# A change to a kernel

A Trainium2 kernel in raw Bass. Each change is traced through the code before it is run; then its result is given, and at the end why.

## The inputs

From the reference program:

~~~python
D_MODEL = 1024
BATCH = 1
SEQ = 256
DEPTH = 2
N_MEM = 256
D_MIX = D_MODEL
CONV_HEADS = 4
CONV_DIM = D_MIX // 4
CONV_WIDTH = 3
REC_HEADS = 4
REC_DIM = D_MIX // 2
REC_HEAD_DIM = REC_DIM // REC_HEADS
REC_EXPAND = 128
REC_FDIM = REC_HEADS * REC_EXPAND
CHUNK = 64
POOL_DIM = D_MIX - CONV_DIM - REC_DIM
POOL_WINDOWS = (2, 4, 8, 16)
POOL_GROUP = POOL_DIM // len(POOL_WINDOWS)
D_IN = 3 * CONV_DIM + 2 * REC_FDIM + 2 * REC_DIM + POOL_DIM
CA_HEADS = 4
CA_HEAD_DIM = D_MODEL // CA_HEADS
D_FF = 2816
ALPHA = (2.0 * DEPTH) ** 0.25
BETA = (8.0 * DEPTH) ** -0.25
LN_EPS = 1e-5
RMS_EPS = 1e-6
GRID_W = 64
CTX_LEN = 256
N_MIXERS = 2
N_HEADS = 8
N_KV_HEADS = 2
HEAD_DIM = D_MODEL // N_HEADS
KV_REP = N_HEADS // N_KV_HEADS
QKV_DIM = (N_HEADS + 2 * N_KV_HEADS) * HEAD_DIM
Q_BLOCK = 128
WINDOW = 128
ROPE_THETA = 10000.0
NEG_INF = -1e30
N_WINDOW_LAYERS = DEPTH // N_MIXERS
PEER_HEADS = 8
PEER_TOPK = 16
N_KEYS = 128
N_EXPERTS = N_KEYS * N_KEYS
PEER_QDIM = 256
def setup_inputs(seed=0):
    out = dict(first_inputs(seed))
    for name, value in second_inputs(seed + 1).items():
        if name != "x":
            out[name + "_2"] = value
    return out
def setup_inputs(seed=0):
    import zlib
    import numpy as np
    out = dict(_drawn_inputs(seed))
    spreads = {}
    factors = {'rec_norm_g': 8.0,
     'pool_scale': 7.025,
     'norm1_gain_2': 8.0,
     'norm2_gain_2': 4.326,
     'q_norm_gain_2': 8.0,
     'k_norm_gain_2': 8.0,
     'attn_sinks_2': 8.0}
    for name, (base, spread) in spreads.items():
        noise = np.random.default_rng([zlib.crc32(name.encode()), seed]).standard_normal(out[name].shape)
        drawn = base * np.exp(spread * noise) if base else spread * noise
        out[name] = __import__('jax').numpy.asarray(drawn.astype(out[name].dtype))
    for name, factor in factors.items():
        out[name] = (out[name] * factor).astype(out[name].dtype)
    return out
~~~

## The kernel

This version passes the check below. Parts that the changes do not touch are left out, as marked.

~~~python
from contextlib import ExitStack, contextmanager
import numpy as np
import concourse.bass as bass
from concourse import mybir
F32 = mybir.dt.float32
BF16 = mybir.dt.bfloat16
U32 = mybir.dt.uint32
U8 = mybir.dt.uint8
ALU = mybir.AluOpType
ACT = mybir.ActivationFunctionType
AX = mybir.AxisListType.X
P = 128
D = 1024
KT = D // P
T = 256
NB = T // P
L = 2
FT = 2816 // P
ALPHA = (2.0 * L) ** 0.25
LN_EPS = 1e-5
RMS_EPS = 1e-6
CHUNK = 64
REC_H = 4
CA_H = 4
CA_SCALE = 256.0 ** -0.5
HEADS = 8
GROUPS = 2
REP = HEADS // GROUPS
SCALE = 128.0 ** -0.5
N_KEYS = 128
N_EXPERTS = N_KEYS * N_KEYS
PEER_H = 8
TOPK = 16
SLOTS = PEER_H * TOPK
LOWEST = -3.0e38
NEG = -1e30
WR = 4
MIX_CHUNKS = 64
ADA_CHUNKS, QKV_CHUNKS, WO_CHUNKS, PQ_CHUNKS = 48, 12, 8, 16
# ... lines 40 to 46 stand in the diff
LAYER_1 = FIRST_ADA + SECOND_CHUNKS
GR = 8
FT_STEP = 4
# ... lines 50 to 56 stand in the diff
N_PAIRS = NB * SLOTS
PEER_PARTS = ((0, 0, 1, (0,) * 15, 0),
              (0, 1, 2, (1, 0, 1, 0, 1) + (0, 1, 0, 1, 0) + (1, 0, 1, 0, 0), 0),
              (0, 2, 4, (1,) * 15, 7),
              (0, 4, 8, (3, 2, 2, 3, 2) + (2, 2, 2, 3, 2) + (2, 2, 3, 2, 2), 22),
              (1, 0, 4, (2,) * 13 + (1,) * 2, 90),
              (1, 4, 8, (3,) * 15, 118))
LAG = 4
FEW = 8
QUERY_PARTS = (0, 2), (2, 4), (4, 8), (8, 12), (12, 16)
QUERY_BANKS = 0, 1, 0, 1, 0
SCORE_AT = 0, 512, 0, 1024, 1536
LAST_PART = len(QUERY_PARTS) - 1
AHEAD_CHUNKS = QUERY_PARTS[LAST_PART][0]
LAST_QUERIES, PART_SCORES, PART_TAKES = (0, 1, 2, 3), (0, 5), ((0, 1), (5, 6))
ATT_SCORES, ATT_MAX, ATT_OVER = (8, 14, 20, 26), (13, 19, 25, 31), (15, 21, 27, 33)
ATT_PV, ATT_OUT = (19, 25, 31, 37), (23, 29, 35, 41)
WO_SLOTS = tuple(42 + 4 * i // 3 for i in range(WO_CHUNKS))
B1_ADD, B1_MEAN, B1_STD, B1_NORM = 56, 57, 61, 62
PQ_SLOTS = tuple(63 + 4 * i // 3 for i in range(PQ_CHUNKS))
B1_TM, B1_SCORES = 63 + LAG, (84, 90)
BLOCK_CHUNKS = WO_CHUNKS + PQ_CHUNKS
KEPT_WO = 1, 3, 5, 7
KEPT_PQ = (1, 3, 5, 7, 9, 11, 13), (0, 2, 4, 6, 7, 9, 11, 13, 14)
LAST_WRING = 2
# ... lines 82 to 94 left out
HEAD_SLOTS = GR
# ... lines 96 to 103 left out
CONSTS = dict(ident=128, mean_d=128, rot=128, cos=256, sin=256, iota=16, rcount=512, restart=256)
# ... lines 105 to 112 left out
AHEAD = dict(chunk_done=WR, gate_done=2, up_done=2, down_done=2, row_used=GR, h_done=1, z_done=1, hidden_done=1)
class Lane:
    def __init__(self, eng, refills=()):
        self.eng, self.refills, self.loops, self.count = eng, refills, [], {}
# ... lines 117 to 126 left out
    def next(self, sem, by=1):
        self.skip(sem, by)
        return self.now(sem)
    def adds(self, sem, by=1):
# ... lines 131 to 143 left out
def program(nc, a, out):
    with ExitStack() as ctx:
        def sems(names):
            return [ctx.enter_context(nc.semaphore(n)) for n in names.split()]
        (consts_in, window_in, vecs_in, first_in, x_mem_masks_in, ctx_in, subk_in) = sems(
            "consts_in window_in vecs_in first_in x_mem_masks_in ctx_in subk_in")
# ... lines 150 to 166 left out
        (c_silu, c_rows_in, c_rows_silu, ada_used, ada_taken, ada_done, mods_done, gains_done, early_part_done) = sems(
            "c_silu c_rows_in c_rows_silu ada_used ada_taken ada_done mods_done gains_done early_part_done")
# ... lines 169 to 185 left out
        rows_in = sems(" ".join(f"rows_{s}" for s in range(GR)))
# ... lines 187 to 192 left out
        ada_in = sems(" ".join(f"ada_in_{s}" for s in range(GR)))
# ... lines 194 to 205 left out
        x_t = view(sb("x_t", KT * T), 0, KT, T)
        mem_tile = sb("mem_t", KT * T)
        mem_t = view(mem_tile, 0, KT, T)
        window = view(mem_tile, 0, NB, T)
# ... lines 210 to 212 left out
        rows = view(ring, 0, GR, D)
        fw = view(ring, GR * D, 2, 3, D)
# ... lines 215 to 219 left out
        cc, n_consts = columns(CONSTS)
        fc, n_first = columns(FIRST)
        sc_, n_second = columns(SECOND)
        consts = sb("consts", n_consts + 2 * P)
        masks_u32 = consts[:, n_consts:n_consts + 2 * P].bitcast(U32)
        masks = consts[:, n_consts:n_consts + 2 * P].bitcast(U8).rearrange("p (i t) -> p i t", t=P)
# ... lines 226 to 234 left out
        idx_now = view(sb("idx_now", 2 * GR, U32), 0, 2, GR)
# ... lines 236 to 239 left out
        c_rows = fw[:, 0, 0:2, :]
        ada_unread = fw[:, 1, 0, :]
# ... lines 242 to 250 left out
        def const(name, *dims):
            at, n = cc[name]
            return view(consts, at, *(dims or (n,)))
        ident, mean_d, rot = const("ident"), const("mean_d"), const("rot")
# ... lines 255 to 314 left out
        cand2 = view(arena, 12800, PEER_H, TOPK * TOPK)
        onehot = [arena[:, at:at + D].bitcast(BF16).rearrange("p (h k a) -> p h k a", k=TOPK, a=TOPK)
                  for at in (8192, 12800)]
        pscore2 = view(arena, 14848, 2 * PEER_H, N_KEYS)
        ada_row = [view(arena, at, 512) for at in (16896, 18532)]
        mod_row = view(arena, 6144, 512)
        row_acc = view(arena, 6656, 512)
        mod_tm = view(mem_tile, 7 * T, P)
        mod_rows = nc.dram_tensor("mod_rows", (2, ADA_CHUNKS * P), F32, kind="Internal").ap()
        ps_a = ctx.enter_context(nc.psum_tensor("ps_a", [P, 2048], F32))
        ps_b = ctx.enter_context(nc.psum_tensor("ps_b", [P, 1024], F32))
        ps_c = ctx.enter_context(nc.psum_tensor("ps_c", [P, 512], F32))
        ps_d = ctx.enter_context(nc.psum_tensor("ps_d", [P, 512], F32))
        acc_t = view(ps_a, 0, KT, T)
        spare_list = view(arena, 12416, 1, P)
        whole_places = [[place] for place in (
            h2[:, :, LAST_BLOCK], h_tm[:, 1, :].rearrange("p (k c) -> p k c", c=P), view(arena, 17920, KT, P),
            view(arena, 9216, KT, P), view(arena, 13824, KT, P), view(arena, 15872, KT, P), view(mem_tile, 3 * T, KT, P),
            view(consts, cc["rcount"][0], KT, P), view(vec_tile, 0, KT, P), view(arena, 16896, KT, P))]
        kept_places = [
            whole_places + [[view(mem_tile, 0, 4, P), view(mem_tile, 15 * P, 1, P), spare_list, gates[:, 1:2, :],
                             idx[:, 1:2, :].bitcast(F32)]],
            whole_places + [[view(consts, cc["rot"][0], 5, P), view(mem_tile, 14 * P, 2, P), spare_list]] + [
                [ctx_t.rearrange("p k t -> p (k t)")[:, i * D:(i + 1) * D].rearrange("p (k c) -> p k c", c=P)]
                for i in range(2)]]
# ... lines 340 to 345 stand in the diff
                if k < part.shape[1]:
                    return part[:, k, :]
                k -= part.shape[1]
        def query_place(l, i):
            return (l * N_PAIRS + 1 + i) % PAIRS
        block = ctx.enter_context(nc.Block())
        @block.sync
        def _(eng):
            sp = Lane(eng, ("chunk_done", "gate_done", "up_done", "down_done"))
            eng.dma_start(second[:, :], a["vecs2"]).then_inc(vecs_in, 16)
            def load(s, row):
                eng.wait_ge(chunk_done, sp.next(chunk_done))
                eng.dma_start(wring[:, s, :], row).then_inc(weights_in[s], sp.adds(weights_in[s], 16))
            def chunk_loads(src, at, n, first=0):
                turns = n // WR
                per = {f"weights_{s}": 16 for s in range(WR)}
                if turns > 2:
                    with sp.loop(turns, chunk_done=WR, **per) as i:
                        for s in range(WR):
                            load(s, src[bass.ds(i * WR + (at + s), 1), :, :].rearrange("a p c -> (a p) c"))
                else:
                    for j in range(n):
                        load((first + j) % WR, src[bass.ds(at + j, 1), :, :].rearrange("a p c -> (a p) c"))
            def ff_loads(tile, ft, part):
                eng.wait_ge(ff_done[part], sp.next(ff_done[part]))
                eng.dma_start(
                    fw[:, ft % 2, part, :],
                    a["ffn"][bass.ds(tile, 1), part, :, :].rearrange("a p c -> (a p) c")).then_inc(
                    ff_in[part][ft % 2], sp.adds(ff_in[part][ft % 2], 16))
# ... lines 375 to 394 stand in the diff
            eng.wait_ge(mods_done, 5)
            ff_per = {f"{n}_in_{s}": 16 for n in ("gate", "up", "down") for s in range(2)}
            ff_turn = {k: 16 * FT_STEP // 2 for k in ff_per} | dict(gate_done=FT_STEP, up_done=FT_STEP,
                                                                    down_done=FT_STEP)
            for l in range(L):
                mix_at, row_at = l * MIX_CHUNKS, CTX_MOD_ROWS + 4 * l
                for w in range(2):
                    for ft in range(2):
                        for part in range(3):
                            ff_loads(l * (2 * FT) + (w * FT + ft), ft, part)
                    if w == 0:
                        mod_row_loads(row_at)
                    else:
                        chunk_loads(a["mix_w"], mix_at + (MIX_CHUNKS - WR), WR)
                        mod_row_loads(row_at + 1)
                        mod_row_loads(row_at + 2)
                    with sp.loop(FT_TURNS, **ff_turn) as i:
                        for ft in range(FT_STEP):
                            for part in range(3):
                                ff_loads(i * FT_STEP + (l * (2 * FT) + (w * FT + 2 + ft)), ft, part)
                    if w == 0:
                        chunk_loads(a["mix_w"], mix_at, MIX_CHUNKS - WR)
                    else:
                        mod_row_loads(row_at + 3)
            def place_load(place, chunk_at):
                k = 0
                for part in place:
                    n = part.shape[1]
                    eng.dma_start(part, a["second_w"][chunk_at].rearrange("p (k c) -> p k c", c=P)[:, k:k + n, :]).then_inc(
                        kept_in, 16)
                    k += n
            def last_loads(at):
                for i in range(2):
                    place_load(last_places[i], at + PQ_AT + AHEAD_CHUNKS + LAST_WRING + i)
                chunk_loads(a["second_w"], at + PQ_AT + AHEAD_CHUNKS, LAST_WRING)
            def kept_load(l, at, i):
                place_load(kept_places[l][i], at + QKV_CHUNKS + KEPT[l][i])
# ... lines 432 to 435 left out
            def ring_loads(l, at):
                for i, c in enumerate(RING[l]):
                    load((LAST_WRING + i) % WR, a["second_w"][at + QKV_CHUNKS + c])
                eng.wait_ge(chunk_done, sp.now(chunk_done, -WR))
            def query_loads(l, at, i0, i1):
                for i in range(i0, i1):
                    eng.dma_start(pairs[:, query_place(l, i), :, :],
                                  a["second_w"][at + PQ_AT + 2 * i:at + PQ_AT + 2 * i + 2].rearrange(
                                      "a p c -> p a c")).then_inc(query_in[i], 16)
            mod_row_loads(MOD_ROWS - 1)
            chunk_loads(a["second_w"], FIRST_ADA, 2 * WR)
            for done in ff_done:
                eng.wait_ge(done, AHEAD[done.name] + L * 2 * FT)
            eng.wait_ge(row_used, GR + 4 * SLOTS)
            for i in range(0, AHEAD_CHUNKS // 2, 2):
                query_loads(0, FIRST_ADA, i, i + 2)
                if i < QKV_CHUNKS - 2 * WR:
                    chunk_loads(a["second_w"], FIRST_ADA + 2 * WR + i, 2, i)
            chunk_loads(a["second_w"], FIRST_ADA + QKV_CHUNKS, WR)
# ... lines 455 to 458 left out
            chunk_loads(a["second_w"], FIRST_ADA + QKV_CHUNKS + WR, WO_CHUNKS - WR)
            kept_loads(0, FIRST_ADA)
            last_loads(FIRST_ADA)
            eng.wait_ge(po_tm_done, 1)
            kept_load(0, FIRST_ADA, TABLE_PLACE)
            ring_loads(0, FIRST_ADA)
            chunk_loads(a["second_w"], LAYER_1 + ADA_CHUNKS, 4)
# ... lines 466 to 469 left out
            query_loads(1, LAYER_1 + ADA_CHUNKS, 0, 4)
            chunk_loads(a["second_w"], LAYER_1 + ADA_CHUNKS + WR, QKV_CHUNKS - WR)
            query_loads(1, LAYER_1 + ADA_CHUNKS, 4, AHEAD_CHUNKS // 2)
            chunk_loads(a["second_w"], LAYER_1 + ADA_CHUNKS + QKV_CHUNKS, WO_CHUNKS)
            eng.wait_ge(roped, 3 * (HEADS // 2 + 1) + 1)
            kept_loads(1, LAYER_1 + ADA_CHUNKS)
            kept_load(1, LAYER_1 + ADA_CHUNKS, TABLE_PLACE)
            last_loads(LAYER_1 + ADA_CHUNKS)
            ring_loads(1, LAYER_1 + ADA_CHUNKS)
            eng.wait_ge(x_final, sp.next(x_final, KT + (L * NB - 1) * KT))
            eng.dma_start(out[:, :, FIRST_BLOCK], x_t[:, :, FIRST_BLOCK]).then_inc(stored, 16)
            for k in range(0, KT, KT // 2):
                ks = slice(k, k + KT // 2)
                eng.wait_ge(x_final, sp.next(x_final, KT // 2))
                eng.dma_start(out[:, ks, LAST_BLOCK], x_t[:, ks, LAST_BLOCK]).then_inc(stored, 16)
            eng.wait_ge(stored, 48)
        @block.gpsimd
        def _(eng):
            po = Lane(eng, ("row_used",))
            G = nc.gpsimd
            def pause():
                eng.sem_inc(pool_pause, 1)
            def gather(table, where, at=0, n=SLOTS):
                per = {f"rows_{s}": 32 for s in range(GR)}
                with po.loop(n // (2 * GR), row_used=2 * GR, idx_now_done=2, **per) as i:
                    for half in range(2):
                        eng.wait_ge(row_used, po.now(row_used, -1))
                        G.tensor_copy(
                            idx_now[:, half, :], where[:, bass.ds(i * (2 * GR) + (at + half * GR), GR)]).then_inc(
                                idx_now_done, po.adds(idx_now_done))
                        eng.wait_ge(idx_now_done, po.now(idx_now_done))
                        for s in range(GR):
                            eng.wait_ge(row_used, po.next(row_used))
                            pause()
                            G.indirect_dma_start(
                                rows[:, s, :], None, table,
                                bass.IndirectOffsetOnAxis(ap=idx_now[:, half, s:s + 1], axis=0)).then_inc(
                                    rows_in[s], po.adds(rows_in[s], 16))
            eng.dma_start(c_rows, a["c_rows"]).then_inc(c_rows_in, 16)
            for j in range(ROW_TILES):
                if j == URGENT_TILES:
                    eng.wait_ge(early_part_done, 1)
# ... lines 512 to 518 stand in the diff
                         **{f"rows_{s}": 64 * SLOTS // (2 * GR) for s in range(GR)})
            rows_of_tables = a["peer_uv"].rearrange("n (c d) -> (n c) d", c=2)
            with po.loop(L, idx_done=1, **slots) as l:
                eng.wait_ge(idx_done, po.next(idx_done))
                pause()
                gather(rows_of_tables, idx[:, bass.ds(l, 1), :].rearrange("p a s -> p (a s)"))
                gather(rows_of_tables, idx_v[:, bass.ds(l, 1), :].rearrange("p a s -> p (a s)"))
            eng.wait_ge(row_used, po.now(row_used))
            for done in ff_done:
                eng.wait_ge(done, po.next(done, L * 2 * FT))
            for l in range(L):
                for n in range(N_PAIRS):
                    b, s = n // SLOTS, n % SLOTS
                    if (b, s) in [(part[0], part[1] * TOPK) for part in PEER_PARTS] + [(0, FEW)]:
                        eng.wait_ge(idx_done, po.next(idx_done))
                        pause()
                    if l or n >= PAIRS:
                        eng.wait_ge(pair_used, po.next(pair_used))
                    if 1 <= n <= AHEAD_CHUNKS // 2:
                        eng.wait_ge(query_used, po.next(query_used, 2))
                    slot = (l * N_PAIRS + n) % PAIRS
                    G.indirect_dma_start(
                        pairs[:, slot, :, :].rearrange("p c d -> p (c d)"), None, a["peer_uv"],
                        bass.IndirectOffsetOnAxis(ap=idx[:, b, s:s + 1], axis=0)).then_inc(
                            pairs_in[slot], po.adds(pairs_in[slot], 16))
        @block.tensor
        def _(eng):
# ... lines 546 to 593 left out
            def ada_row_half(h):
                for s in range(WR):
                    if h == 1:
                        eng.wait_ge(early_in[s], 16)
                        w = rows[:, GR - WR + s, :]
                    else:
                        w = chunk(s)
                    for k in range(2):
                        ins = mm(ps_b[0:2, h % 2 * 512:(h % 2 + 1) * 512], cond[:, 4 * s + 2 * k:4 * s + 2 * k + 2],
                                 w[:, k * 512:(k + 1) * 512], start=s + k == 0, stop=(s, k) == (WR - 1, 1))
                    if h != 1:
                        ins.then_inc(chunk_done, pe.adds(chunk_done))
                if h == 1:
                    ins.then_inc(early_part_done, pe.adds(early_part_done))
            def ada_columns(h):
                eng.wait_ge(ada_taken, pe.next(ada_taken))
                for q in range(4):
                    ins = mm(ps_d[:, h * 8 + 2 * q:h * 8 + 2 * q + 2], ada_row[h % 2][0:2, q * P:(q + 1) * P],
                             ident[0:2, 0:2], start=True, stop=True)
                ins.then_inc(ada_done, pe.adds(ada_done))
# ... lines 614 to 626 left out
            def spare_products(bank, n):
                for _ in range(n):
                    mm(bank[:, 0:T], ident, x_t[:, 0, :], start=True, stop=True)
            def rms(cols=ALL):
                mean_of(sq2[:, :, cols], ps_c[:, cols], mean_d, sq2_done, 4).then_inc(ms2_done, pe.adds(ms2_done))
            def mod_ready(k):
                eng.wait_ge(mod2_done, pe.next(mod2_done))
            def qk_stats(n, g, rope):
# ... lines 635 to 637 left out
                mm(ps_a[:, D:D + 512], mean_d, view(arena, 9216 + 512 * g, 512), start=True, stop=True).then_inc(
# ... lines 639 to 877 left out
            def weighted_sums(l):
                def ctx_piece(n):
# ... lines 880 to 913 left out
                    elif n == CTX_STATS:
                        eng.wait_ge(qk_sq_done, pe.next(qk_sq_done))
                        mm(ps_d[:, :], mean_d, view(arena, 9216 + 512 * 4, 512), start=True, stop=True).then_inc(
# ... lines 917 to 919 left out
                def second_block(n):
# ... lines 921 to 938 left out
                    if n == B1_MEAN:
                        mean_of(sq_b, ps_c[:, LAST_BLOCK], mean_d, sq2_done, 4).then_inc(ms2_done, pe.adds(ms2_done))
# ... lines 941 to 983 left out
                                     skip_group_check=True)
                    for k in range(KT if b else 0):
                        ins = mm(ps_a[:, b * D + k * P:b * D + (k + 1) * P], pairs[:, at % PAIRS, 1, k * P:(k + 1) * P],
                                 diags[:, at % DIAGS, :], start=False, stop=n % SLOTS == SLOTS - 1,
                                 skip_group_check=True)
                        if n == N_PAIRS - 1 and k == KT // 2 - 1:
                            ins.then_inc(tail_done, pe.adds(tail_done))
                    ins.then_inc(pair_used, pe.adds(pair_used))
                    second_block(n)
                    if l == 0:
                        ctx_piece(n)
            def finish():
                eng.wait_ge(pout_done, pe.next(pout_done, NB))
                for k in range(KT):
                    for b in range(NB):
                        ins = nc.tensor.transpose(acc_t[:, k, b * P:(b + 1) * P], h_tm[:, b, k * P:(k + 1) * P], ident)
                ins.then_inc(po_tm_done, pe.adds(po_tm_done))
            eng.sem_inc(chunk_done, AHEAD["chunk_done"])
            eng.sem_inc(gate_done, AHEAD["gate_done"])
            eng.sem_inc(up_done, AHEAD["up_done"])
            eng.sem_inc(down_done, AHEAD["down_done"])
            eng.wait_ge(c_silu, pe.next(c_silu))
            ada_row_half(0)
            ada_row_half(1)
            eng.wait_ge(consts_in, 16)
# ... lines 1009 to 1016 stand in the diff
            mod_row_part(0, 0, WR)
            mod_row_part(1, 0, WR)
            attention([0, 1], False)
            acc_groups(o_t)
            eng.wait_ge(subk_in, 16)
            peer_scores()
            eng.wait_ge(x_mem_masks_in, 48)
            eng.wait_ge(zeros_set, 1)
            def clear_sums():
                for j in range(4):
                    mm(ps_a[:, j * 512:(j + 1) * 512], zeros[:, 0:P], zeros[:, :], start=True, stop=False,
                       skip_group_check=True)
            def feed_forward(h_ready):
                def gate_up(ft, first=False):
                    bank = ps_b[:, (ft % 2) * 512:(ft % 2 + 1) * 512]
                    for part in range(2):
                        eng.wait_ge(ff_in[part][ft % 2], pe.next(ff_in[part][ft % 2], 16))
                        for k in range(KT):
                            if first and part == 0:
                                h_ready(k)
                            ins = mm(bank[:, part * T:(part + 1) * T], fw[:, ft % 2, part, k * P:(k + 1) * P],
                                     x_t[:, k, :], start=k == 0, stop=k == KT - 1)
                        ins.then_inc(ff_done[part], pe.adds(ff_done[part]))
                def down(ft, last=False):
                    eng.wait_ge(hidden_done, pe.next(hidden_done))
# ... lines 1042 to 1066 left out
                mm(ps_d[0:2, :], mean_d[:, 0:2], row_acc, start=True, stop=True).then_inc(
# ... lines 1068 to 1070 left out
            def mean_of_pairs(bank, ready):
                for j in range(4):
                    eng.wait_ge(ready, pe.next(ready))
                    ins = mm(bank, mean_d, sq[:, 2 * j, :], start=j == 0, stop=j == 3)
# ... lines 1075 to 1116 left out
            for l in range(L):
# ... lines 1118 to 1140 left out
                for g in range(4):
                    group(g, 2 * g + 2, x_t, h_take if g == 0 else None)
                for g in range(4, 12):
                    group(g, 2 * g + 2, x_t, tm=g < 6)
# ... lines 1145 to 1158 left out
                for j in range(2):
                    eng.wait_ge(o_square_done, pe.next(o_square_done))
                    ins = mm(ps_a[:, j * 512:(j + 1) * 512], mean_d, view(arena, 8704 + 512 * j, 512),
# ... lines 1162 to 1175 left out
                for g in range(20, 24):
                    group(g, 2 * g + 2, x_t, h_take if g == 20 else None)
# ... lines 1178 to 1221 left out
            for l in range(L):
                if l == 0:
                    eng.wait_ge(std_done, 4 * L)
                    mod_row_part(NORM_BANK, 0, 1)
                    mean_of(sq2, ps_c[:, 0:T], mean_d, sq2_done, KT).then_inc(ms2_done, pe.adds(ms2_done))
# ... lines 1227 to 1237 left out
        def _(eng):
# ... lines 1239 to 1262 left out
            def mod_row_take(i, bank, row):
# ... lines 1264 to 1276 left out
                at = ROW_AT[i] * 512
# ... lines 1278 to 1367 left out
            def first_scores(l):
                ac.skip(chunk_done, WO_CHUNKS)
                rms(x_t, l, 1, 0, x_added, FIRST_BLOCK)
# ... lines 1371 to 1424 left out
            def weighted_sums(l):
                def second_block(n):
# ... lines 1427 to 1433 left out
                    if n == B1_ADD:
                        ac.skip(chunk_done, RING_WO)
                        ac.skip(kept_used, len(KEPT_WO))
                        for j in range(4):
                            eng.wait_ge(x_added, ac.next(x_added, 2))
                            act(sq_b[:, 2 * j:2 * j + 2, :], x_t[:, 2 * j:2 * j + 2, LAST_BLOCK], ACT.Square).then_inc(
# ... lines 1440 to 1486 left out
                def ctx_piece(n):
# ... lines 1488 to 1497 left out
                    elif n == X_RMS:
                        eng.wait_ge(x_final, ac.now(x_final, -KT))
                        squares(x_t, cols=FIRST_BLOCK)
# ... lines 1501 to 1509 left out
                for b, h0, h1, after, begin in PEER_PARTS[EARLY_PARTS:]:
                    gelus(at, begin + sum(after[:10]))
                    top_exps(b, h0, h1)
                    at = begin + sum(after[:10])
                gelus(at, N_PAIRS)
            def ada_row_take(h):
                if h == 1:
                    eng.wait_ge(early_part_done, ac.next(early_part_done))
                else:
                    eng.wait_ge(chunk_done, ac.next(chunk_done, WR))
                act(ada_row[h % 2][0:2, :], ps_b[0:2, h % 2 * 512:(h % 2 + 1) * 512], ACT.Copy).then_inc(
                    ada_taken, ac.adds(ada_taken))
            def peer_gelu():
                eng.wait_ge(dots_done, ac.next(dots_done))
                act(wts[:, :], dots[:, :], ACT.Gelu_apprx_tanh).then_inc(gelu_done, ac.adds(gelu_done))
            eng.sem_inc(h_done, AHEAD["h_done"])
            eng.sem_inc(z_done, AHEAD["z_done"])
            eng.wait_ge(vecs_in, 16)
            at = sc_["c"][0]
            act(cond[:, :], second[:, at:at + 2 * KT], ACT.Silu).then_inc(c_silu, ac.adds(c_silu))
            eng.wait_ge(c_rows_in, 16)
            act(c_rows, c_rows, ACT.Silu).then_inc(c_rows_silu, ac.adds(c_rows_silu))
            ada_row_take(0)
            ada_row_take(1)
            eng.wait_ge(ctx_in, 16)
# ... lines 1535 to 1541 stand in the diff
            mod_row_take(0, 0, ada_row[0])
            mod_row_take(1, 1, ada_row[1])
            attention([0, 1], False)
            peer_scores(ctx_t, 0, 1)
            def feed_forward():
                def tile(ft):
                    eng.wait_ge(up_done, ac.next(up_done))
                    act(
                        silu[:, ft % 2, :], ps_b[:, (ft % 2) * 512:(ft % 2) * 512 + T], ACT.Silu).then_inc(
                            silu_done, ac.adds(silu_done))
                tile(0)
                with ac.loop(FT_TURNS, up_done=FT_STEP, silu_done=FT_STEP, hidden_done=FT_STEP):
                    for q in range(FT_STEP):
                        eng.wait_ge(hidden_done, ac.now(hidden_done))
                        tile(q + 1)
                        ac.skip(hidden_done, 1)
                eng.wait_ge(hidden_done, ac.now(hidden_done))
                tile(FT - 1)
                ac.skip(hidden_done, 2)
            def layer_norm(n):
                r = mix_resid if n == 1 else resid
                for j in range(4):
                    eng.wait_ge(centred_done, ac.next(centred_done))
                    act(
                        sq[:, 2 * j:2 * j + 2, :], r[:, 2 * j:2 * j + 2, :], ACT.Square).then_inc(
# ... lines 1567 to 1569 left out
                for k in range(KT):
                    if k % 2 == 0:
                        eng.wait_ge(scaled_done, ac.next(scaled_done))
                    act(x_t[:, k, :], r[:, k, :], ACT.Identity, scale=vec(cur, fc, "ln_g", n * KT + k),
# ... lines 1574 to 1662 left out
            for l in range(L):
# ... lines 1664 to 1668 left out
                else:
                    ac.skip(x_final, KT)
                    rms(x_t, l, 0, 0, x_final, LAST_BLOCK)
                qkv(l, 2, True)
                block_attention(l)
                first_scores(l)
                weighted_sums(l)
        @block.vector
        def _(eng):
            ve = Lane(eng, ("down_done",))
            V = nc.vector
            def bcast(ap, *shape):
                return ap.to_broadcast([P, *shape])
            def modulation(l, j0, j1, product):
                at = sc_["ada_b"][0] + ADA_CHUNKS * l
                V.tensor_tensor(mods[:, l, j0:j1], product,
                                bcast(second[:, at + j0:at + j1].unsqueeze(2), j1 - j0, 2),
                                ALU.add).then_inc(mods_done, ve.adds(mods_done))
            def gain(l, part):
                eng.wait_ge(mods_done, ve.now(mods_done))
                at = sc_[("gain1", "gain2")[part]][0] + 8 * l
                V.scalar_tensor_tensor(gains[:, l, part], mods[:, l, 24 * part + 8:24 * part + 16, :], 1.0,
                                       bcast(second[:, at:at + 8].unsqueeze(2), 8, 2), ALU.add, ALU.mult).then_inc(
                    gains_done, ve.adds(gains_done))
                eng.wait_ge(gains_done, ve.now(gains_done))
            tiles_done = [0]
            def ada_tiles(n):
                for j in range(tiles_done[0], min(tiles_done[0] + n, ROW_TILES)):
# ... lines 1697 to 1703 stand in the diff
                    eng.wait_ge(dve_step, ve.now(dve_step))
                    ins.then_inc(ada_used, ve.adds(ada_used))
                    eng.wait_ge(ada_used, ve.now(ada_used))
                    tiles_done[0] += 1
            def rms(src, cols=ALL):
                n = cols.stop - cols.start
                eng.wait_ge(std2_done, ve.next(std2_done))
                V.reciprocal(std[:, cols], std[:, cols]).then_inc(dve_step, ve.adds(dve_step))
                eng.wait_ge(dve_step, ve.now(dve_step))
                for j in range(4):
                    V.tensor_tensor(h2[:, 2 * j:2 * j + 2, cols], src[:, 2 * j:2 * j + 2, cols],
                                                         bcast(std[:, cols].unsqueeze(1), 2, n), ALU.mult).then_inc(
                                                             norm2_done, ve.adds(norm2_done))
            def qk_norm(g, rope, key_at, tiles=0, inside=None):
                raw, r = qk_raw[g], qk_r[:, 2 * g:2 * g + 2, :]
                out = qk_n[:, 2 * g:2 * g + 2, :] if g < 4 else keys_t[:, :, key_at:key_at + T]
                eng.wait_ge(qkv_taken, ve.next(qkv_taken))
                if g == 4:
                    ve.skip(qkv_taken, 1)
                ada_tiles(tiles)
                eng.wait_ge(qk_std_done, ve.next(qk_std_done))
                V.reciprocal(r, r).then_inc(dve_step, ve.adds(dve_step))
                if inside:
                    inside()
                if rope:
# ... lines 1729 to 1899 left out
            def dot_slot(s, h, out, acc):
                eng.wait_ge(rows_in[s], ve.next(rows_in[s], 16))
                eng.wait_ge(row_used, ve.now(row_used, 1))
                V.scalar_tensor_tensor(acc[s % 2], rows[:, s, :], 1.0, h, ALU.mult, ALU.mult,
                                       accum_out=out).then_inc(row_used, ve.adds(row_used))
            def sum_slot(s, w, acc, first=False):
                eng.wait_ge(rows_in[s], ve.next(rows_in[s], 16))
                if first:
                    ins = V.tensor_scalar(acc[s % 2], rows[:, s, :], w, None, ALU.mult)
                else:
                    eng.wait_ge(row_used, ve.now(row_used, 1))
                    ins = V.scalar_tensor_tensor(acc[s % 2], rows[:, s, :], w, acc[s % 2], ALU.mult, ALU.add)
                ins.then_inc(row_used, ve.adds(row_used))
            def some_slots(summing, h, at, n, acc):
                for q in range(at, at + n):
                    if summing:
                        sum_slot(q % GR, wts[:, q:q + 1], acc, q < 2)
                    else:
                        dot_slot(q % GR, h, dots[:, q:q + 1], acc)
# ... lines 1919 to 1925 left out
            def turn_slots(summing, h, at, n, acc):
                for q in range(at, at + n):
                    if summing:
                        sum_slot(q % GR, stage[:, q:q + 1], acc)
                    else:
                        dot_slot(q % GR, h, stage[:, q:q + 1], acc)
# ... lines 1932 to 1948 left out
            per_turn = dict(row_used=TURN_SLOTS, dve_step=1, **{f"rows_{s}": 16 * TURN_SLOTS // GR for s in range(GR)})
            def gated_add_block(l, b):
                for k in range(KT):
# ... lines 1952 to 1956 left out
                    tokens = x_t[:, k, b * P:(b + 1) * P]
# ... lines 1958 to 2043 left out
            def weighted_sums(l):
# ... lines 2045 to 2052 left out
                def second_block(n):
# ... lines 2054 to 2057 left out
                    if n == B1_ADD:
                        eng.wait_ge(chunk_done, ve.next(chunk_done, RING_WO))
                        eng.wait_ge(kept_used, ve.next(kept_used, len(KEPT_WO)))
                        for k in range(KT):
                            V.scalar_tensor_tensor(x_t[:, k, LAST_BLOCK], ps_a[:, D + k * P:D + (k + 1) * P],
                                                   mods[:, l, 16 + k, 0:1], x_t[:, k, LAST_BLOCK], ALU.mult,
                                                   ALU.add).then_inc(x_added, ve.adds(x_added))
                    if n == B1_NORM:
                        rms(x_t, LAST_BLOCK)
                        ve.skip(chunk_done, len(RING[l]) - RING_WO)
                        ve.skip(kept_used, len(KEPT_PQ[l]))
                def slots(n0, n1):
                    for n in range(n0, n1):
# ... lines 2071 to 2074 left out
                        if l == 0 and n == X_NORM:
                            rms(x_t, FIRST_BLOCK)
# ... lines 2077 to 2090 left out
                        continue
                    if (b, h0) == (0, 2):
                        eng.wait_ge(kept_used, ve.next(kept_used, len(last_places)))
                    lo = h0 - h0 % NEAR
                    for step in range(5):
                        search_keys(step, b, h0, h1, lo)
                        if GATED_AT.get(p) == step:
                            gate_experts(*PEER_PARTS[p - 1][:3])
                            eng.wait_ge(dve_step, ve.now(dve_step))
                            if p == EARLY_PARTS:
                                eng.wait_ge(tm_taken, ve.next(tm_taken))
                        slots(at, at + after[step])
                        at += after[step]
                    sums_of_best(h0, h1, lo)
                    for step in range(5):
                        search_sums(step, b, h0, h1, lo)
                        slots(at, at + after[5 + step])
                        at += after[5 + step]
                    for part in range(ID_PARTS):
                        expert_ids(l, b, part, h0, h1, lo=lo)
                        slots(at, at + after[10 + part])
                        at += after[10 + part]
                    if p + 1 not in GATED_AT:
                        gate_experts(b, h0, h1)
                        eng.wait_ge(dve_step, ve.now(dve_step))
# ... lines 2116 to 2122 stand in the diff
                V.tensor_tensor(lbs[:, 24:28], raw[0], raw[1], ALU.max).then_inc(dve_step, ve.adds(dve_step))
                eng.wait_ge(dve_step, ve.now(dve_step))
                V.tensor_tensor(lbs[:, 0:4], raw[0], lbs[:, 24:28], ALU.subtract).then_inc(dve_step, ve.adds(dve_step))
                eng.wait_ge(dve_step, ve.now(dve_step))
                V.tensor_tensor(lbs[:, 4:8], raw[1], lbs[:, 24:28], ALU.subtract).then_inc(lb_max, ve.adds(lb_max))
                eng.wait_ge(lb_exp, ve.next(lb_exp))
                V.tensor_tensor(lbs[:, 16:20], lbs[:, 8:12], lbs[:, 12:16], ALU.add).then_inc(dve_step, ve.adds(dve_step))
                eng.wait_ge(dve_step, ve.now(dve_step))
                V.reciprocal(lbs[:, 20:24], lbs[:, 16:20]).then_inc(dve_step, ve.adds(dve_step))
                eng.wait_ge(dve_step, ve.now(dve_step))
                for l in range(L):
                    V.tensor_tensor(
                        lbs[:, 4 * l:4 * l + 4], lbs[:, 8 + 4 * l:12 + 4 * l], lbs[:, 20:24], ALU.mult).then_inc(
                            dve_step, ve.adds(dve_step))
                eng.wait_ge(dve_step, ve.now(dve_step))
                V.tensor_tensor(lbs[:, 8:12], lbs[:, 0:4], lbs[:, 4:8], ALU.add).then_inc(dve_step, ve.adds(dve_step))
                eng.wait_ge(dve_step, ve.now(dve_step))
                for l, upto in enumerate((lbs[:, 0:4], lbs[:, 8:12])):
                    V.tensor_tensor(raw[l], upto, lbs[:, 0:4], ALU.subtract).then_inc(dve_step, ve.adds(dve_step))
                eng.wait_ge(dve_step, ve.now(dve_step))
                for l in range(L):
                    V.tensor_scalar(
                        vec(first, fc, "omlb", l * n_first, 4), raw[l], -1.0, 1.0, ALU.mult, ALU.add).then_inc(
                            dve_step, ve.adds(dve_step))
                eng.wait_ge(dve_step, ve.now(dve_step))
            V.memset(zeros[:, :], 0.0).then_inc(zeros_set, ve.adds(zeros_set))
# ... lines 2149 to 2157 left out
            ada_tiles(URGENT_TILES)
            ve.skip(chunk_done, FIRST_ADA - WR)
            rms(ctx_t)
            eng.wait_ge(ada_done, ve.next(ada_done, FIRST_ADA // WR))
            modulation(0, 0, FIRST_ADA, ps_d[:, 0:2 * FIRST_ADA].rearrange("p (j w) -> p j w", w=2))
            modulation(0, FIRST_ADA, 16, ada_cols[:, 0:URGENT_TILES, :])
            gain(0, 0)
            ada_tiles(EARLY_TILES)
            ve.skip(chunk_done, QKV_CHUNKS)
# ... lines 2167 to 2172 left out
            modulation(0, 16, 24, ada_cols[:, 16 - FIRST_ADA:24 - FIRST_ADA, :])
            eng.wait_ge(mods_done, ve.now(mods_done))
            project_out(ctx_t, 0, 1, 2)
            ada_tiles(ROW_TILES - G2_TILES - tiles_done[0])
            modulation(0, 24, 40, ada_cols[:, 24 - FIRST_ADA:40 - FIRST_ADA, :])
# ... lines 2178 to 2181 left out
            ada_tiles(G2_TILES)
            modulation(0, 40, 48, ada_cols[:, 40 - FIRST_ADA:, :])
# ... lines 2184 to 2266 left out
            def layer_norm(fed=True, r=resid):
# ... lines 2268 to 2271 left out
                for j in range(4):
# ... lines 2273 to 2278 left out
                    V.scalar_tensor_tensor(
                        r[:, 2 * j:2 * j + 2, :], x_t[:, 2 * j:2 * j + 2, :], ALPHA, acc_t[:, 2 * j:2 * j + 2, :],
# ... lines 2281 to 2475 left out
            for k in range(KT):
                eng.wait_ge(h_done, ve.now(h_done, KT - 1 - k))
                V.tensor_tensor(sq2[:, k, :], x_t[:, k, :], x_t[:, k, :], ALU.mult).then_inc(
                    sq2_done, ve.adds(sq2_done))
            for l in range(L):
                rms(x_t, LAST_BLOCK if l else ALL)
                if l == 0:
                    ve.skip(chunk_done, WR)
                ve.skip(chunk_done, QKV_CHUNKS)
# ... lines 2485 to 2494 left out
                project_out(x_t, l, 0, 0, FIRST_BLOCK)
                eng.wait_ge(x_added, ve.now(x_added))
                rms(x_t, FIRST_BLOCK)
# ... lines 2498 to 2508 left out
def shape_constants():
    t = np.arange(T)
    c = {"ident": np.eye(P), "mean_d": np.full((P, P), 1.0 / D)}
# ... lines 2512 to 2534 left out
    consts = np.concatenate([np.asarray(c[n], np.float32).reshape(P, -1) for n in CONSTS], 1)
    return consts, np.stack(masks, 1).astype(np.uint8).reshape(P, -1).view(np.uint32), window
def laid_out(x):
# ... lines 2538 to 2550 left out
    for l in range(L):
# ... lines 2552 to 2554 left out
        cb, cc, ch, rq, rf, ri, rg, pu = np.split(x["w_in"][l], np.cumsum([256, 256, 256, 512, 512, 512, 512]), axis=1)
        ca_v, ca_k = tm_chunks(x["ca_v"][l]), fm_chunks(x["ca_k"][l])
        mixw += [ca_v[:2], fm_chunks(rf), fm_chunks(rq), tm_chunks(ri), fm_chunks(ch), fm_chunks(cc), fm_chunks(cb),
                 fm_chunks(pu), fm_chunks(rg), ca_v[2:6], ca_k[:6], fm_chunks(x["w_out"][l]), ca_k[6:],
                 fm_chunks(x["ca_q"][l]), ca_v[6:], fm_chunks(x["ca_o"][l])]
        if l == 0:
            secw.append(ada_chunks(x["ada_w_2"][0][:, :FIRST_ADA * P]))
# ... lines 2562 to 2575 left out
    rows = lambda v: np.broadcast_to(v.reshape(1, -1), (P, v.size))
    parts = dict(ada_b=fm(x["ada_b_2"]), gain1=fm(x["norm1_gain_2"]), gain2=fm(x["norm2_gain_2"]),
                 q_gain=x["q_norm_gain_2"].T, k_gain=x["k_norm_gain_2"].T, sinks=rows(x["attn_sinks_2"][0]),
                 c=np.stack([fm(x["c_2"][0]), fm(x["c_ctx_2"])], 2))
    consts, masks, window = shape_constants()
    return dict(consts=consts, masks=masks, window=window, vecs1=np.concatenate(vecs1, 1),
                vecs2=np.concatenate([parts[n].reshape(P, -1) for n in SECOND], 1),
                x_t=act(x["x"][0]), mem_t=act(x["mem"][0]), ctx_t=act(x["ctx_2"][0]), ffn=np.concatenate(ffn),
                mix_w=np.concatenate(mixw), second_w=np.concatenate(secw),
                ada_rows=row_chunks(x["ada_w_2"][0][:, FIRST_ADA * P:]),
                c_rows=np.broadcast_to(np.stack([x["c_2"][0], x["c_ctx_2"]]), (P, 2, D)),
# ... lines 2587 to 2602 left out
~~~

## The check

Each version is built for the chip and then run in the instruction-level simulator with its race detector on. The run must end, and the outputs must be finite and agree with the reference within bounds. A version can fail by a data race, a semaphore race, a deadlock, NaN or inf, wrong values, a read of memory that it has not written, or a refusal by the build. The simulator fills memory that was never written with NaN and refuses most reads of bytes that still belong to an earlier tile. The race detector takes semaphore waits and drains, with what follows from them, as order. Queue order serves between TensorE's matmuls and transposes, except in the row-tile case below; on another engine it does not order a compute instruction's write after an earlier compute instruction's read, whatever the distance. It also counts as data races, when nothing orders them, two engines on one PSUM bank and 32-partition quadrant, reads included; two matmuls from different row tiles of one tiling mode into one bank and quadrant; and two Pool instructions in which different Q7 cores both read or both write the same 16 partitions, the cores being counted from each operand's start partition. A wait on an engine's compute instruction covers its earlier compute instructions. Most reads of SBUF or PSUM bytes last written under another tensor's name are refused, padding included.

## Change 1, to the kernel above

~~~diff
--- before.py
+++ after.py
@@ -40,7 +40,7 @@
 MOD_ROWS = ADA_CHUNKS // WR
 CTX_MOD_ROWS = 3
 ROW_AT = 0, 1, 2, 4, 3, 5, 6, 7, 8, 9, 10, 11
-FIRST_ADA = 12
+FIRST_ADA = 8
 ROW_TILES = ADA_CHUNKS - FIRST_ADA
 SECOND_CHUNKS = QKV_CHUNKS + WO_CHUNKS + PQ_CHUNKS
 PQ_AT = QKV_CHUNKS + WO_CHUNKS
@@ -50,7 +50,7 @@
 FT_TURNS = (FT - 2) // FT_STEP
 TURN_SLOTS = 2 * GR
 FT_SLOTS = TURN_SLOTS // FT_STEP
-URGENT_TILES, EARLY_TILES, G2_TILES = 4, 7, 8
+URGENT_TILES, EARLY_TILES, G2_TILES = 8, 7, 8
 ROW_LOADS = (FIRST_ADA - WR + QKV_CHUNKS + WO_CHUNKS + 2 * PQ_CHUNKS) // WR + CTX_MOD_ROWS + 1
 PAIRS = 7
 DIAGS = 3
@@ -340,6 +340,12 @@
         last_places = [[qk_n[:, :, FIRST_BLOCK]], [view(arena, 15360, 4, P), view(arena, 13312, 4, P)]]
         TABLE_PLACE = 1
         NORM_BANK = 3
+        EARLY_CONSTS = cc["mean_d"][0] + P
+        def ada_place(j):
+            if WR <= j < URGENT_TILES:
+                tile = (mem_tile[:, :], x_t.rearrange("p k t -> p (k t)"))[(j - WR) // 2]
+                return tile[:, j % 2 * D:(j % 2 + 1) * D]
+            return rows[:, j % GR, :]
         KEPT_DMAS = [sum(len(place) for place in kept_places[l] + last_places) for l in range(L)]
         def part_of(place, k):
             for part in place:
@@ -375,20 +381,23 @@
             chunk_loads(a["second_w"], 0, WR)
             for s in range(WR):
                 eng.dma_start(rows[:, GR - WR + s, :], a["second_w"][WR + s]).then_inc(early_in[s], 16)
-            eng.dma_start(consts[:, 0:n_consts], a["consts"]).then_inc(consts_in, 16)
+            eng.dma_start(consts[:, 0:EARLY_CONSTS], a["consts"][:, 0:EARLY_CONSTS]).then_inc(consts_in, 16)
             eng.dma_start(ctx_t, a["ctx_t"]).then_inc(ctx_in, 16)
             chunk_loads(a["second_w"], 2 * WR, FIRST_ADA - 2 * WR)
+            def mod_row_loads(i):
+                chunk_loads(a["second_w"], LAYER_1 + WR * ROW_AT[i], WR)
+            chunk_loads(a["second_w"], FIRST_ADA, WR)
             eng.dma_start(first, a["vecs1"]).then_inc(first_in, 16)
             eng.dma_start(subk, a["subk"]).then_inc(subk_in, 16)
-            def mod_row_loads(i):
-                chunk_loads(a["second_w"], LAYER_1 + WR * ROW_AT[i], WR)
-            chunk_loads(a["second_w"], FIRST_ADA, QKV_CHUNKS)
+            eng.dma_start(consts[:, EARLY_CONSTS:n_consts], a["consts"][:, EARLY_CONSTS:]).then_inc(first_in, 16)
+            chunk_loads(a["second_w"], FIRST_ADA + WR, QKV_CHUNKS - WR)
             mod_row_loads(0)
             mod_row_loads(1)
             chunk_loads(a["second_w"], FIRST_ADA + QKV_CHUNKS, WO_CHUNKS)
             mod_row_loads(2)
             chunk_loads(a["second_w"], FIRST_ADA + PQ_AT, PQ_CHUNKS)
             eng.dma_start(masks_u32, a["masks"]).then_inc(x_mem_masks_in, 16)
+            eng.wait_ge(ada_used, URGENT_TILES)
             eng.dma_start(x_t, a["x_t"]).then_inc(x_mem_masks_in, 16)
             eng.dma_start(mem_t, a["mem_t"]).then_inc(x_mem_masks_in, 16)
             chunk_loads(a["second_w"], FIRST_ADA + PQ_AT, PQ_CHUNKS)
@@ -512,7 +521,7 @@
                     eng.wait_ge(weights_in[WR - 1], 32)
                 if j >= GR:
                     eng.wait_ge(ada_used, j - GR + 1)
-                eng.dma_start(rows[:, j % GR, :], a["ada_rows"][j]).then_inc(ada_in[j % GR], 16)
+                eng.dma_start(ada_place(j), a["ada_rows"][j]).then_inc(ada_in[j % GR], 16)
             eng.wait_ge(ada_used, ROW_TILES)
             pause()
             slots = dict(row_used=2 * SLOTS, idx_now_done=4 * SLOTS // (2 * GR),
@@ -1009,8 +1018,6 @@
             ada_columns(0)
             ada_columns(1)
             rms()
-            ada_row_half(2)
-            ada_columns(2)
             qkv(0)
             qk_stats(4, 3, False)
             pe.skip(qk_std_done, 1)
@@ -1535,7 +1542,6 @@
             eng.wait_ge(eps_set, ac.next(eps_set))
             squares(ctx_t)
             deviation()
-            ada_row_take(2)
             eng.wait_ge(gains_done, ac.next(gains_done))
             modulate(0, 0, 1)
             qkv(0, 0)
@@ -1697,7 +1703,7 @@
                     eng.wait_ge(ada_in[j % GR], ve.next(ada_in[j % GR], 16))
                     for c in range(2):
                         eng.wait_ge(dve_step, ve.now(dve_step))
-                        ins = V.scalar_tensor_tensor(ada_unread, rows[:, j % GR, :], 1.0, c_rows[:, c, :], ALU.mult,
+                        ins = V.scalar_tensor_tensor(ada_unread, ada_place(j), 1.0, c_rows[:, c, :], ALU.mult,
                                                      ALU.mult, accum_out=ada_cols[:, j, c:c + 1])
                         if c == 0:
                             ins.then_inc(dve_step, ve.adds(dve_step))
@@ -2116,7 +2122,7 @@
                 slots(at, N_PAIRS)
                 gated_add_block(l, 1)
             def lower_bounds():
-                eng.wait_ge(first_in, 16)
+                eng.wait_ge(first_in, 32)
                 eng.wait_ge(consts_in, 16)
                 V.tensor_copy(iota_b[:, :], iota).then_inc(dve_step, ve.adds(dve_step))
                 raw = [vec(first, fc, "lb", l * n_first, 4) for l in range(L)]
~~~

### Trace

1. The hunks, in order.
- `FIRST_ADA` 12 to 8: ROW_TILES 36 to 40, ROW_LOADS 19 to 18, LAYER_1 48 to 44.
- `URGENT_TILES` 4 to 8.
- New `EARLY_CONSTS` and `ada_place`, touching `mem_tile`, `x_t` and `rows`.
- Sync queue: `consts` split in two, with the second part on `first_in`; the 12-chunk load split 4 + 8; a new wait on `ada_used`.
- Pool queue: the destination becomes `ada_place(j)`.
- Tensor queue: `ada_row_half(2)` and `ada_columns(2)` removed (ps_b, ps_d, chunk_done, ada_done).
- Scalar queue: `ada_row_take(2)` removed.
- Vector queue: the product reads `ada_place(j)`; `lower_bounds` waits for `first_in` 32.

2. Constants. EARLY_CONSTS = 128 + 128 = 256, so the first DMA brings `ident` and `mean_d`. The early tensor work after `eng.wait_ge(consts_in, 16)` is `ada_columns`, which reads `ident[0:2, 0:2]`, and `rms()`, which reads `mean_d`. Both lie inside 0:256.

3. ada_place by hand. For j = 0..3 it gives rows 0..3. For j=4 it gives (0)//2 = 0, mem_tile 0:1024; j=5 gives mem_tile 1024:2048; j=6 gives x_t 0:1024; j=7 gives x_t 1024:2048. From j=8 on it gives rows j % 8, so j=12 is rows 4 and j=39 is rows 7. Each tensor is KT*T = 2048 columns wide, so nothing runs over. The DMA writes and the vector read use the same function and the same tensor names, so bytes and names match.

4. Is a slot of `rows` overwritten while in use? Rows 4..7 hold the early weights from the sync queue, read by `ada_row_half(1)`. The first tile load into rows 4 is now j=12. At j == 8 the Pool queue waits for `early_part_done` 1, raised by the last matmul of half 1, so the weights have been read. Rows 0 at j=8 needs ada_used >= 1, the release of tile 0. At j=12, `ada_used` >= 5 also means that the first add on ada_in[4] was consumed. At j=39 the wait is 32, so tile 31 is released. This closes.

5. Can the `weights_in[WR - 1], 32` wait before j=8 hang? `chunk_loads(..., 8, 0)` has turns 0 and an empty range, so issues nothing. The second load on slot 3 is now in `chunk_loads(a["second_w"], FIRST_ADA, WR)`. Its chunk_done waits run to 4 + 4 = 8: four from AHEAD and four from `ada_row_half(0)`, which needs only `c_silu` and the first chunks. The value 32 therefore arrives without any ada tile. Tiles 0..7 are issued before this wait, so vector work feeding qkv does not depend on it. No cycle.

6. Are mem_tile and x_t free for those tiles? The Pool DMAs start with no wait, so every printed overwrite must follow. `x_t` and `mem_t` loads stand after `eng.wait_ge(ada_used, URGENT_TILES)`. The eighth ada_used increment is on the second product of tile 7; before it, `dve_step` covers the first product. The increment therefore follows every read of the four borrowed tiles, which followed their DMAs through `ada_in`. Could this wait hang? Tiles 0..7 depend on `c_rows` and their own DMAs, not on anything later in the sync queue. It closes.

7. `mod_tm` is mem_tile 1792:1920, inside tile 5. Could a scalar or other write there come early? The printed `mod_row_take(0, ...)` follows `gains_done`, which follows `gain(0, 0)`, after `ada_tiles(URGENT_TILES)`. The wait on a later vector instruction covers the product reads. `window` shares mem_tile 0:512; its load is in left-out lines, and with `mem_t` filling the whole tile there the printed lines show no early write.

8. Removed matmul block and its waits. `ada_columns(2)` waited for the third ada_taken. What follows is `qkv(0)`. `ada_columns(0)` and `(1)` wait for ada_taken 1 and 2, after the scalar engine read ps_b banks 0 and 1, so reuse of ps_b is ordered. ps_d holds columns 0:16, from h*8 + 2q with h = 0, 1. The vector engine waits `FIRST_ADA // WR` = 2 on ada_done and reads 0:16. Reuse of ps_d follows the modulated input of qkv, which waits for `gains_done` behind that read.

9. Counts. chunk_done: the tensor engine made 4 + 4 before qkv, now 4; `ve.skip(chunk_done, FIRST_ADA - WR)` is 4; the scalar engine's second `next(WR)` went with take(2). The sync loads are 4, then 4 + 8 = 12 qkv chunks, all multiples of WR, so the slots stay aligned. With n=8, turns is 2, so the plain branch loads slots 0..3 twice. ROW_LOADS is (4+12+8+32)/4 + 4 = 18, one group of four fewer, which agrees.

10. Tiles and mods. `modulation(0, 8, 16, ada_cols[:, 0:8])` matches eight tiles. The 16:24 call takes ada_cols 8:16, needing 16 tiles: 8 + 7 plus what qk_norm runs, against 4 + 7 for 12 before. 24:40 takes 16:32 after ROW_TILES - 8 = 32 tiles, and 40:48 takes 32:40. mods_done still reaches 5 for the ff loads. Weights: `row_chunks` starts at FIRST_ADA*P, and `ada_chunks` supplies chunks 0..7, so the values follow.

11. Late constants. Does anything read columns from 256 before they land? `iota` is copied in `lower_bounds` after `first_in` 32, the sum of both DMAs, so neither alone can satisfy it. rot, cos, sin, rcount and restart serve roped or mixing work; `qk_stats(4, 3, False)` for the context passes no rope. The Trainium skill, on DMA, warns that a shared completion count must reach the full total before it proves anything; 32 is that total. Call sites of `lower_bounds` and any further `first_in` wait lie in left-out lines.

12. Can `first_in` 32 hang? Both DMAs are issued after chunk_loads(8, 4), which step 5 showed to pass, and before the loads that wait for qkv. No.

13. ada_row[0] is next written by `mod_row_take(0, ...)`, which follows the context's `qkv(0, 0)` and is ordered after `ada_columns(0)`. A vector read of x_t or mem_tile is an ordinary fp32 SBUF operand. ada_cols grows by 4 tiles, 32 bytes per partition, if sized by ROW_TILES.

14. Weighing: no printed line yields a fault. The riskiest new access is the Pool DMA into `mem_tile` and `x_t`, closed by `eng.wait_ge(ada_used, URGENT_TILES)` ahead of their real loads; the residual doubt is readers of the late constants in left-out lines. The forecast is that it passes.

Verdict before the run: it passes the check (chance of passing: 82 in 100).

### Result

The version passed the check. It also gave the right result on a Trainium2 chip.

## Why change 1 passed

A near version failed with a semaphore race:

~~~text
SemaphoreRace: PE (I-3626) waits for semaphore $100 consts_in >= 16, which can be met by SP (I-65) (incremented it to 16) and also by SP (I-77) (incremented it to 32): on hardware the wait may pass after either.
~~~

From that version to this one:

~~~diff
--- before.py
+++ after.py
@@ -390,5 +390,5 @@
             eng.dma_start(first, a["vecs1"]).then_inc(first_in, 16)
             eng.dma_start(subk, a["subk"]).then_inc(subk_in, 16)
-            eng.dma_start(consts[:, EARLY_CONSTS:n_consts], a["consts"][:, EARLY_CONSTS:]).then_inc(consts_in, 16)
+            eng.dma_start(consts[:, EARLY_CONSTS:n_consts], a["consts"][:, EARLY_CONSTS:]).then_inc(first_in, 16)
             chunk_loads(a["second_w"], FIRST_ADA + WR, QKV_CHUNKS - WR)
             mod_row_loads(0)
@@ -2123,6 +2123,6 @@
                 gated_add_block(l, 1)
             def lower_bounds():
-                eng.wait_ge(first_in, 16)
-                eng.wait_ge(consts_in, 32)
+                eng.wait_ge(first_in, 32)
+                eng.wait_ge(consts_in, 16)
                 V.tensor_copy(iota_b[:, :], iota).then_inc(dve_step, ve.adds(dve_step))
                 raw = [vec(first, fc, "lb", l * n_first, 4) for l in range(L)]
~~~

The place that could most easily break is the split of the `consts` load into two DMAs. In the near version both parts raise `consts_in`: SP (I-65) takes it to 16 and SP (I-77) to 32. PE (I-3626) waits for `consts_in >= 16`, so increments from either DMA can meet it and the wait names no one transfer. PE's printed wait is `eng.wait_ge(consts_in, 16)`, ahead of `ada_columns`, which reads `ident`, and `rms()`, which reads `mean_d`.

The passing version sends the second part to `first_in`. `consts_in` then has one printed increment, and 16 means that columns 0:256 have landed. `first_in` now has two increments, but the printed wait on it, `eng.wait_ge(first_in, 32)` in `lower_bounds`, asks for the sum of both, which no single DMA supplies.

The deciding rule is the message's: a wait may not be one that either of two different increments can meet, when neither is held back until the other has been made or the wait has passed. The Trainium skill, on DMA, gives the ground: engines finish independently, so with two DMAs on one semaphore an intermediate count does not tell which bytes landed.

The borrowed `mem_tile` and `x_t` slots hold through `eng.wait_ge(ada_used, URGENT_TILES)` before the real loads. A run without that line: not run.

The trace in hindsight. The forecast was right. Step 11 judged the lines that differ from the near version, though not PE's wait on which that version fails: it found that `first_in` 32 is the sum of two DMAs and that neither alone meets it. Step 2 placed the early reads of `ident` and `mean_d` inside columns 0:256, though it did not state that `consts_in` keeps a single increment. Step 6 closed the borrowed tiles. Steps 7, 11 and 14 left doubts on unprinted lines: the `window` load, further `first_in` waits and readers of the late constants. The pass reports no fault there for this build, and the chip run gave the right result.

To carry over. When one load is split into two DMAs, check every wait on the semaphore that each half raises: a wait for 16 becomes ambiguous once a second DMA, not itself held back until that wait has passed or the first DMA's increment has been made, raises the same semaphore, while a wait for the full total of both stays sound.
